# Forward pass of two mixing layers with SiLU-gated feed-forward blocks

A Trainium2 kernel in Tile, and a series of changes to it. Each change is traced through the code, then its result is given.

The kernel keeps a residual stream of 1,024 features by 512 tokens as eight `h` tiles in SBUF and passes it through `even`, `odd` and `ffn`, the last `ffn` call ending in `finish`, which normalises and stores `out`. Most matmuls split each float32 operand into a float32r high part and a remainder, and `mm3` adds three products of the parts in one PSUM tile. In `ffn`, `product` forms the gate and up blocks from seven half-size products whose operands `token_side` and `weight_side` prepare. In `attention`, trip n forms the scores of head n while head n-1, called `prev`, is multiplied with its values; the generators `cmp_probs` and `query_tile` are advanced a little at a time as the steps pass. Every tile belongs to a tag with a fixed number of slots, and the scheduler derives the semaphores and the hand-over of slots from the readers and writers of each tile.

## The inputs

The reference program's inputs, by name, type and shape:

~~~text
x: float32 [1, 512, 1024]
mix_norm: float32 [2, 1024]
ffn_norm: float32 [2, 1024]
final_norm: float32 [1024]
even_w_in: float32 [1, 1024, 4096]
hgrn_lower_bounds: float32 [2, 512]
hgrn_out_norm: float32 [1, 128]
ret_out_norm: float32 [1, 128]
even_w_out: float32 [1, 1024, 1024]
odd_w_in: float32 [1, 1024, 1840]
cmp_pos_k: float32 [1, 32, 64]
cmp_pos_v: float32 [1, 32, 64]
cmp_w1_k: float32 [1, 2048, 64]
cmp_w2_k: float32 [1, 64, 64]
cmp_w1_v: float32 [1, 2048, 64]
cmp_w2_v: float32 [1, 64, 64]
odd_w_out: float32 [1, 1024, 1024]
ffn_w_gate_up: float32 [2, 1024, 5632]
ffn_w_down: float32 [2, 2816, 1024]
~~~

## The kernel

This version passes the check below. Parts that the changes do not touch are left out, as marked.

~~~python
from collections import deque
import numpy as np
import concourse.bacc as bacc
import concourse.bass as bass
import concourse.tile as tile
from concourse import mybir
from concourse.bass_utils import run_bass_kernel_spmd
F32 = mybir.dt.float32
F32R = mybir.dt.float32r
U8 = mybir.dt.uint8
AF = mybir.ActivationFunctionType
ALU = mybir.AluOpType
AX = mybir.AxisListType
PSUM = bass.MemoryType.PSUM
P = 128
T = 512
TH = T // 2
D = 1024
KD = D // P
FH = 2816
NF = FH // P
GROUPS = (2, 4, 4, 4, 4, 4)
WN = 1024
WS = 512
NT = T // P
EPS = 1e-6
NEG = -1e30
NHEAD = 16
START = "x0 f0 x1 x2 x3 f1 x4 q0 x5 x6 q1 x7"
WARM = 10
OUT_ORDER = (0, 4, 1, 5, 2, 6, 3, 7)
BANK_OUT = (0, 3)
OWN_DOWN = (0, 3, 6)
WHOLE = 2
BORROW = (2, 3)
AHEAD = 4
LEVELS = (16, 8, 4, 2, 1)
LOG_DECAY = np.log(1.0 - np.exp2(-5.0 - np.arange(4)))
GAMMA = [[float(np.exp(P * g))] * NT for g in LOG_DECAY]
C_GAIN = 0
C_LB = 40
C_HN = 48
C_RN = 49
C_POS = 50
C_VALID = 82
C_N = 83
class Core:
    def __init__(self, tc, io):
        self.tc, self.nc, self.io = tc, tc.nc, io
        self.turn = 1
    def load(self, ap, parts=1):
        n = ap.shape[1]
        raw = self.wp.tile([P, WN], F32, tag="raw", name="raw", bufs=3)
        for i in range(parts):
            part = slice(i * n // parts, (i + 1) * n // parts)
            self.nc.sync.dma_start(raw[:, part], ap[:, part])
        return raw
    def weight(self, ap, pool=False, parts=1):
        return self.split(self.load(ap, parts), ap.shape[1], pool)
    def split(self, raw, n, pool):
        nc = self.nc
        out = []
        for o in range(0, n, WS):
            m = min(WS, n - o)
            wh = self.wp.tile([P, WS], F32R, tag="wh", name="wh", bufs=7)
            wl = self.wp.tile([P, WS], F32R, tag="wl", name="wl", bufs=7)
            nc.scalar.copy(wh[:, :m], raw[:, o:o + m])
            (nc.gpsimd if pool else nc.vector).tensor_tensor(wl[:, :m], raw[:, o:o + m], wh.bitcast(F32)[:, :m],
                                                             ALU.subtract)
            out.append((wh, wl))
        return out
    def bank(self, i, name):
        return self.psp.tile([P, T], F32, tag=f"m{i % 2}", name=name, bufs=1)
    def mm3(self, ps, ah, al, bh, bl, start, stop, more=False):
        mm = self.nc.tensor.matmul
        mm(ps, ah, bh, start=start, stop=False, skip_group_check=more)
        mm(ps, ah, bl, start=False, stop=False, skip_group_check=more)
        return mm(ps, al, bh, start=False, stop=stop, skip_group_check=more)
    def dense_t(self, ps, w, xs):
        n = len(xs)
        for k, (xh, xl) in enumerate(xs):
            wh, wl = w[k * P // WS]
            c = slice(k * P % WS, k * P % WS + P)
            self.mm3(ps, wh[:, c], wl[:, c], xh, xl, k == 0, k == n - 1)
    def norm_tile(self, k, h, gain, acc):
        nc = self.nc
        g = self.par[:, C_GAIN + 8 * gain + k:C_GAIN + 8 * gain + k + 1]
        xh = self.sp.tile([P, T], F32R, tag="xh", name="xh", bufs=8)
        xl = self.sp.tile([P, T], F32R, tag="xl", name="xl", bufs=8)
        self.split_ins = nc.scalar.activation(xh, h, AF.Identity, scale=g).ins
        nc.vector.scalar_tensor_tensor(xl, h, g, xh.bitcast(F32), ALU.mult, ALU.subtract)
        if acc is not None:
            self.square(k, h, acc)
        return xh, xl
    def square(self, k, h, acc, pool=False):
        nc = self.nc
        if k == 0:
            nc.scalar.activation(acc, h, AF.Square)
        else:
            sq = self.sp.tile([P, T], F32, tag="tmp", name="sq", bufs=2)
            nc.scalar.activation(sq, h, AF.Square)
            (nc.gpsimd if pool else nc.vector).tensor_tensor(acc, acc, sq, ALU.add)
    def rstd(self, ps, n, out, t=None, last=None):
        nc = self.nc
        if t is None:
            t = self.sp.tile([P, T], F32, tag="tmp", name="rt", bufs=2)[:, :ps.shape[1]]
        nc.scalar.activation(t, ps, AF.Ln, bias=self.eps, scale=1.0 / n)
        nc.scalar.activation(out, t, AF.Exp, scale=-0.5)
        nc.vector.scalar_tensor_tensor(t, out, -0.5 / n, out, ALU.mult, ALU.mult)
        nc.vector.scalar_tensor_tensor(t, ps, n * EPS, t, ALU.add, ALU.mult)
        nc.vector.scalar_tensor_tensor(out if last is None else last, t, 1.5, out, ALU.add, ALU.mult)
    def row_rstd(self, acc, ps):
        nc = self.nc
        nc.tensor.matmul(ps, self.ones, acc, start=True, stop=True)
        r = self.sp.tile([P, T], F32, tag="rstd", name="rstd", bufs=1)
        self.rstd(ps, D, r)
        return r
    def token_rstd(self, r, ps):
        nc = self.nc
        for t in range(NT):
            nc.tensor.transpose(ps[:, t * P:(t + 1) * P], r[:, t * P:(t + 1) * P], self.ident)
        rt = self.sp.tile([P, NT], F32, tag="rtok", name="rtok", bufs=2)
        nc.vector.tensor_copy(rt, ps.rearrange("p (t c) -> p t c", c=P)[:, :, 0])
        return rt
    def sigmoid(self, out, nz, e):
        nc = self.nc
        nc.vector.tensor_scalar(e, nz, 44.0, None, ALU.min)
        nc.scalar.activation(e, e, AF.Exp)
        nc.scalar.activation(e, e, AF.Ln, bias=1.0)
        nc.vector.tensor_tensor(e, nz, e, ALU.max)
        nc.scalar.activation(out, e, AF.Exp, scale=-1.0)
    def run(self):
        tc, nc, io = self.tc, self.nc, self.io
        with tc.tile_pool(name="sp", bufs=1) as sp, tc.tile_pool(name="wp", bufs=1) as wp, \
                tc.tile_pool(name="ps", bufs=2, space=PSUM) as psp:
            self.sp, self.wp, self.psp = sp, wp, psp
            self.par = sp.tile([P, C_N], F32, name="par")
            self.ident = sp.tile([P, P], F32, name="ident")
            self.ones = sp.tile([P, P], F32, name="ones")
            self.eps = sp.tile([P, 1], F32, name="eps")
# ... lines 141 to 144 left out
            h = [sp.tile([P, T], F32, tag="h", name="h", bufs=KD) for k in range(KD)]
            self.h = h
            raw = [wp.tile([P, WN], F32, tag="raw", name="raw", bufs=3) for _ in range(2)]
# ... lines 148 to 156 left out
            acc = sp.tile([P, T], F32, tag="acc", name="acc", bufs=1)
# ... lines 158 to 167 left out
            self.ffn(outs, io["oout"], 3, 1, None)
    def residual(self, m, ps, gain, acc):
        nc = self.nc
        nc.vector.tensor_tensor(self.h[m], ps, self.h[m], ALU.add)
        return self.norm_tile(m, self.h[m], gain, acc)
    def cut(self, name, src, n, bufs):
        nc = self.nc
        hi = self.fs.tile([P, n], F32R, tag=name + "h", name=name + "h", bufs=bufs)
        lo = self.fs.tile([P, n], F32R, tag=name + "l", name=name + "l", bufs=bufs)
        nc.scalar.copy(hi, src)
        nc.vector.tensor_tensor(lo, src, hi.bitcast(F32), ALU.subtract)
        return hi, lo
    def token_side(self, m, gain, kept, b):
        nc, fs = self.nc, self.fs
        g = self.par[:, C_GAIN + 8 * gain + m:C_GAIN + 8 * gain + m + 1]
        x = fs.tile([P, T], F32, tag=("g", "s", "xg")[min(m // 2, 2)], name="xg", bufs=2)
        nc.scalar.activation(x, self.h[m], AF.Identity, scale=g)
        lo, hi = x[:, :TH], x[:, TH:]
        tr = lambda: fs.tile([P, TH], F32, tag="tr", name="tr", bufs=7)
        if m < 4:
            b[1].append(self.cut("b1", lo, TH, 4))
            t1 = tr()
            nc.vector.tensor_tensor(t1, hi, lo, ALU.subtract)
            b[5].append(self.cut("t1", t1, TH, 4))
            kept.append(x)
            return
        xh, xl = self.cut("b2", x, T, 4)
        b[2].append((xh[:, :TH], xl[:, :TH]))
        b[3].append((xh[:, TH:], xl[:, TH:]))
        y = kept[m - 4]
        t3, t2, t4 = tr(), tr(), tr()
        nc.vector.tensor_tensor(t3, hi, y[:, TH:], ALU.subtract)
        nc.vector.tensor_tensor(t2, t3, y[:, :TH], ALU.add)
        nc.vector.tensor_tensor(t4, lo, t2, ALU.subtract)
        b[7].append(self.cut("t3", t3, TH, 4))
        b[6].append(self.cut("t2", t2, TH, 4))
        b[4].append(self.cut("t4", t4, TH, 4))
    def weight_side(self, j, layer):
        nc, fs = self.nc, self.fs
        raw = []
        for i in range(2):
            w = self.wp.tile([P, WN], F32, tag="raw", name="raw", bufs=3)
            nc.sync.dma_start(w, self.io["gu"][layer, 2 * j + i])
            raw += [w[:, :WS], w[:, WS:]]
        a11, a12, a21, a22 = raw
        sw = lambda: fs.tile([P, WS], F32, tag="sw", name="sw", bufs=4)
        a = {}
        a[1], = self.split(a11, WS, False)
        a[2], = self.split(a12, WS, False)
        s1, s2, s3, s4 = sw(), sw(), sw(), sw()
        nc.vector.tensor_tensor(s1, a21, a22, ALU.add)
        nc.vector.tensor_tensor(s2, s1, a11, ALU.subtract)
        a[5] = self.cut("s", s1, WS, 5)
        nc.vector.tensor_tensor(s3, a11, a21, ALU.subtract)
        a[6] = self.cut("s", s2, WS, 5)
        nc.vector.tensor_tensor(s4, a12, s2, ALU.subtract)
        a[7] = self.cut("s", s3, WS, 5)
        a[4], = self.split(a22, WS, False)
        a[3] = self.cut("s", s4, WS, 5)
        return a
    def ffn(self, outs, w_out, gain, layer, next_gain):
        tc, nc, io, sp = self.tc, self.nc, self.io, self.sp
        with tc.tile_pool(name="fs", bufs=1) as fs, tc.tile_pool(name="fps", bufs=6, space=PSUM) as fps:
            self.fs = fs
            acc = sp.tile([P, T], F32, tag="acc", name="acc", bufs=1)
            b = {i: [] for i in range(1, 8)}
            kept = []
            for i, m in enumerate(OUT_ORDER):
                ps = self.bank(self.turn + 1 + i // 3, "ps_o") if i in BANK_OUT else \
                    fps.tile([P, T], F32, tag="gu", name="ps_o")
                if i in BORROW:
                    raw = self.load(w_out[m])
                    w = [self.cut("s", raw[:, o:o + WS], WS, 5) for o in range(0, WN, WS)]
                else:
                    w = self.weight(w_out[m])
                if i == BANK_OUT[1] and self.last is not None:
                    with tc.issue_after(self.last):
                        self.dense_t(ps, w, outs)
                else:
                    self.dense_t(ps, w, outs)
                nc.vector.tensor_tensor(self.h[m], ps, self.h[m], ALU.add)
                self.token_side(m, gain, kept, b)
                self.square(m, self.h[m], acc)
            def product(i, a, ps=None):
                new = ps is None
                if new:
                    ps = fps.tile([P, T], F32, tag="gu", name=f"p{i}")[:, :TH]
                ah, al = a[i]
                for k, (bh, bl) in enumerate(b[i]):
                    c = slice(k * P, (k + 1) * P)
                    self.mm3(ps, ah[:, c], al[:, c], bh, bl, new and k == 0, k == 3, not new)
                return ps
            r = None
            out = []
            def down(hid, first, ms, last):
                nonlocal acc
                for m in ms:
                    ps = fps.tile([P, T], F32, tag="gu", name="ps_d") if last and m in OWN_DOWN else self.bank(m, "ps_d")
                    self.dense_t(ps, self.weight(io["dn"][layer, m, :, P * first:P * (first + len(hid))]), hid)
                    if last:
                        out.append(self.residual(m, ps, next_gain, acc))
                    else:
                        nc.vector.tensor_tensor(self.h[m], ps, self.h[m], ALU.add)
            before, first, done = None, 0, 0
            for size in GROUPS:
                hid = []
                for j in range(done, done + size):
                    a = self.weight_side(j, layer)
                    g = fs.tile([P, T], F32, tag="g", name="g", bufs=2)
                    s = fs.tile([P, T], F32, tag="s", name="s", bufs=2)
                    c1, c2, c3 = [fs.tile([P, TH], F32, tag="u", name="u", bufs=4) for _ in range(3)]
                    x = product(1, a)
                    nc.scalar.copy(c1, x)
                    y = product(5, a)
                    product(6, a, x)
                    nc.scalar.copy(c2, x)
                    nc.vector.tensor_tensor(g[:, :TH], product(2, a), c1, ALU.add)
                    if r is None:
                        r = self.row_rstd(acc, self.bank(1, "ps_n"))
                    product(7, a, x)
                    nc.scalar.copy(c3, x)
                    nc.vector.tensor_tensor(s[:, TH:], y, c3, ALU.add)
                    product(3, a, y)
                    nc.vector.tensor_tensor(g[:, TH:], y, c2, ALU.add)
                    product(4, a, x)
                    nc.vector.tensor_tensor(s[:, :TH], x, r[:, :TH], ALU.mult)
                    nc.gpsimd.tensor_tensor(s[:, TH:], s[:, TH:], r[:, TH:], ALU.mult)
                    (nc.vector if j == NF - 1 else nc.gpsimd).tensor_tensor(g, g, r, ALU.mult)
                    silu = nc.scalar.activation(g, g, AF.Silu).ins
                    nc.vector.tensor_tensor(g, s, g, ALU.mult)
                    hh = sp.tile([P, T], F32R, tag="xh", name="hh", bufs=8)
                    hl = sp.tile([P, T], F32R, tag="xl", name="hl", bufs=8)
                    nc.scalar.copy(hh, g)
                    nc.vector.tensor_tensor(hl, g, hh.bitcast(F32), ALU.subtract)
                    hid.append((hh, hl))
                    if before:
                        n = KD // size
# ... lines 305 to 307 left out
            with tc.issue_after(silu):
                tc.keep_in_program_order(nc.scalar.preload_act_table_set("natural_log_exp_and_others"))
            if next_gain is None:
                self.finish(hid, [io["dn"][layer, m, :, P * first:] for m in range(KD)], fps)
                return None, None
            acc = sp.tile([P, T], F32, tag="acc", name="acc", bufs=1)
            down(hid, first, range(KD), True)
            return out, acc
    def finish(self, hid, ws, fps):
        nc, fs, sp, h = self.nc, self.fs, self.sp, self.h
        gain = lambda m: self.par[:, C_GAIN + 32 + m:C_GAIN + 33 + m]
        acc = sp.tile([P, T], F32, tag="acc", name="acc", bufs=1)
        for m in range(WHOLE):
            ps = self.bank(m, "ps_d")
            self.dense_t(ps, self.weight(ws[m]), hid)
            nc.vector.tensor_tensor(h[m], ps, h[m], ALU.add)
            self.square(m, h[m], acc)
            nc.scalar.activation(h[m], h[m], AF.Identity, scale=gain(m))
        w = {m: self.weight(ws[m]) for m in range(WHOLE, KD)}
        for half in range(2):
            c = slice(half * TH, (half + 1) * TH)
            for m in range(WHOLE, KD):
                ps = fps.tile([P, T], F32, tag="gu", name="ps_f")[:, :TH]
                self.dense_t(ps, w[m], [(xh[:, c], xl[:, c]) for xh, xl in hid])
                nc.vector.tensor_tensor(h[m][:, c], ps, h[m][:, c], ALU.add)
                sq = fs.tile([P, TH], F32, tag="u", name="sq", bufs=4)
                nc.scalar.activation(sq, h[m][:, c], AF.Square)
                if m < KD - 1:
                    nc.vector.tensor_tensor(acc[:, c], acc[:, c], sq, ALU.add)
                if m < KD - 2:
                    nc.scalar.activation(h[m][:, c], h[m][:, c], AF.Identity, scale=gain(m))
            pn = self.bank(half, "pn")[:, :TH]
            nc.tensor.matmul(pn, self.ones, acc[:, c], start=True, stop=False)
            nc.tensor.matmul(pn, self.ones, sq, start=False, stop=True)
            r = fps.tile([P, T], F32, tag="gu", name="r")[:, :TH]
            r2 = fs.tile([P, TH], F32, tag="tr", name="r2", bufs=7)
            t = fs.tile([P, TH], F32, tag="tr", name="t", bufs=7)
            self.rstd(pn, D, r2, t, r)
            nc.scalar.copy(r2, r)
            for i in (0, 1, 3, 2):
                o = fs.tile([P, 2, TH], F32, tag="sw" if half else ("g", "s")[i // 2], name="o", bufs=4 if half else 2)
                for j in range(2):
                    m = 2 * i + j
                    if i == 3:
                        nc.vector.scalar_tensor_tensor(o[:, j], h[m][:, c], gain(m), r, ALU.mult, ALU.mult)
                    elif i == 2:
                        nc.gpsimd.tensor_tensor(o[:, j], h[m][:, c], r2, ALU.mult)
                    else:
                        nc.vector.tensor_tensor(o[:, j], h[m][:, c], r, ALU.mult)
                nc.sync.dma_start(self.io["out"][2 * i:2 * i + 2, :, c].rearrange("m p t -> p m t"), o)
    def even(self, xs, acc):
        tc, nc, io, sp = self.tc, self.nc, self.io, self.sp
        with tc.tile_pool(name="es", bufs=1) as es, tc.tile_pool(name="eps", bufs=2, space=PSUM) as ep:
            self.es, self.ep = es, ep
            masks = es.tile([P, len(LEVELS) + 1, P], U8, name="masks")
            scan = es.tile([P, T], F32, name="scan")
            self.dec = es.tile([P, 8 * P + 4], F32, name="dec")
            nc.sync.dma_start(self.dec, io["dec"])
            self.masks, self.scan = masks, scan
            lb = es.tile([P, 4], F32, name="lb")
            oml = es.tile([P, 4], F32, name="oml")
            noml = es.tile([P, 4], F32, name="noml")
# ... lines 370 to 384 left out
            def advance(which, n):
                work = wq[which]
                while n and work:
                    try:
                        next(work[0])
                        n -= 1
                    except StopIteration:
                        work.popleft()
            def proj(col, w=None):
                self.turn ^= 1
                ps = self.bank(self.turn, "ps_e")
                self.dense_t(ps, w or self.weight(io["ein"][col]), xs)
                return ps
# ... lines 398 to 401 left out
            r = self.row_rstd(acc, ep.tile([P, T], F32, tag="pn", name="ps_n"))
            rt = self.token_rstd(r, ep.tile([P, T], F32, tag="pn", name="ps_rt"))
            self.r = r
            def values(src, name):
                v = es.tile([P, NT, T], F32, name=name)
                pss = [self.bank(t, "ps_v") if t < 2 and name != "hv" else
                       ep.tile([P, T], F32, tag="po" if t < 2 else "lv", name="ps_v") for t in range(NT)]
# ... lines 409 to 424 left out
            def rqk(name, col):
                t = es.tile([P, T], F32, tag=name, name=name, bufs=2)
                nc.vector.tensor_tensor(t, proj(col), r, ALU.mult)
                return t
# ... lines 429 to 455 left out
            for i in range(8):
                oh = sp.tile([P, T], F32R, tag="xh", name="oh", bufs=8)
                ol = sp.tile([P, T], F32R, tag="xl", name="ol", bufs=8)
# ... lines 459 to 463 left out
    def etile(self, tag, bufs, dt=F32):
        return self.es.tile([P, T], dt, tag=tag, name=tag, bufs=bufs)
# ... lines 466 to 478 left out
    def hgrn_q(self, hd, ps, st):
        nc = self.nc
        z = self.etile("z", 2)
        e = self.etile("e", 2)
        q = self.etile("hq", 3)
        nc.vector.scalar_tensor_tensor(q, ps, -1.0, self.r, ALU.mult, ALU.mult)
        self.sigmoid(z, q, e)
        nc.vector.scalar_tensor_tensor(q, q, -1.0, z, ALU.mult, ALU.mult)
        st["q", hd] = q
    def gate(self, idx, ps, st):
        nc = self.nc
        z = self.etile("z", 2)
# ... lines 491 to 499 left out
    def hgrn(self, hd, st):
# ... lines 501 to 503 left out
        at = es.tile([P, NT, P], F32, tag="at", name="at", bufs=2)
# ... lines 505 to 520 left out
        for s in (64, 32):
            z = level(s)
            yield
            ps = ep.tile([P, T], F32, tag="lv", name="ps_l")
# ... lines 525 to 532 left out
        for i, s in enumerate(LEVELS + (0,)):
# ... lines 534 to 536 left out
            ps = ep.tile([P, T], F32, tag="lv", name="ps_l")
# ... lines 538 to 549 left out
        qp = es.tile([P, n], F32, tag="qp", name="qp", bufs=2)
        g = es.tile([P, NT], F32, tag="g", name="g", bufs=2)
# ... lines 552 to 561 left out
    def state(self, k, scale, v, hd, decay):
        nc, es, ep = self.nc, self.es, self.ep
        n = T - P
        ps = ep.tile([P, T], F32, tag="lv", name="ps_k")
        for t in range(NT - 1):
            nc.tensor.transpose(ps[:, t * P:(t + 1) * P], k[:, t * P:(t + 1) * P], self.ident)
        kt = es.tile([P, n], F32, tag="kt", name="kt", bufs=2)
# ... lines 569 to 573 left out
        ps = ep.tile([P, T], F32, tag="lv", name="ps_s")
# ... lines 575 to 577 left out
        s = es.tile([P, NT - 1, P], F32, tag="state", name="state", bufs=2)
# ... lines 579 to 583 left out
    def retention(self, hd, st):
# ... lines 585 to 588 left out
        ps = ep.tile([P, T], F32, tag="lv", name="ps_r")
# ... lines 590 to 592 left out
        at = es.tile([P, NT, P], F32, tag="at", name="at", bufs=2)
        nc.vector.tensor_tensor(at, tiles(ps), row(0, NT), ALU.mult)
        qp = es.tile([P, T - P], F32, tag="qp", name="qp", bufs=2)
# ... lines 596 to 599 left out
    def head_out(self, idx, at, qp, v, hd, gain, st):
        nc, es, ep = self.nc, self.es, self.ep
        s = self.s
        po = ep.tile([P, T], F32, tag="po", name="po")
# ... lines 604 to 610 left out
        ss = es.tile([P, NT], F32, tag="ss", name="ss", bufs=2)
        rr = es.tile([P, NT], F32, tag="rr", name="rr", bufs=2)
# ... lines 613 to 619 left out
        pn = ep.tile([P, T], F32, tag="pn", name="pn")
# ... lines 621 to 631 left out
    def odd(self, xs, acc):
        tc, nc, io, sp = self.tc, self.nc, self.io, self.sp
        with tc.tile_pool(name="os", bufs=1) as os_, tc.tile_pool(name="ops", bufs=2, space=PSUM) as op:
            self.os, self.op = os_, op
            vt = [os_.tile([P, NT, 2, P], F32R, name=f"v{br}") for br in "sw"]
            kc = os_.tile([P, 64], F32, name="kc")
            nc.gpsimd.memset(kc, 0.0)
            vc = [os_.tile([P, P], F32R, name=f"vc{g}") for g in range(2)]
            for g in range(2):
                nc.gpsimd.memset(vc[g].bitcast(F32), 0.0)
            kk = [tuple(os_.tile([P, 2, T], F32R, name=f"k{p}{g}") for p in "hl") for g in range(2)]
            v3 = os_.tile([P, 2, 2, P], F32, name="v3")
            nc.gpsimd.memset(v3[:, :, :, 64:], 0.0)
            gates = os_.tile([P, NT, 48], F32, name="gates")
            g3 = gates.rearrange("p t (h b) -> p t h b", b=3)
            def proj(col):
                ps = op.tile([P, T], F32, tag="pt", name="ps_o", bufs=3) if col < 2 else \
                    self.bank(col == 3, "ps_o")
                self.dense_t(ps, self.weight(io["oin"][col], col > 5), xs)
                return ps
            with tc.tile_pool(name="oe", bufs=1) as oe:
                self.oe = oe
                w1 = [oe.tile([P, 8, P], F32, tag="w1", name="w1", bufs=2) for _ in range(2)]
                w2 = os_.tile([64, 2, 64], F32, name="w2")
                for i in range(2):
                    nc.sync.dma_start(w1[i], io["w1"][i])
                nc.sync.dma_start(w2, io["w2"])
                pss = [proj(0), proj(1)]
                pn = op.tile([P, T], F32, tag="po", name="ps_n", bufs=1)
                r = self.row_rstd(acc, pn)
                pss += [proj(2), proj(3)]
                rt = self.token_rstd(r, op.tile([P, T], F32, tag="po", name="ps_rt", bufs=1))
                us = []
                for col, ps in enumerate(pss):
                    z = oe.tile([P, T], F32, tag="z", name="z", bufs=3)
                    nc.vector.tensor_tensor(z, ps, r, ALU.mult)
                    if col < 2:
                        us.append(self.compress(col == 1, z, w1[col]))
                    else:
                        for g in range(2):
                            self.keys(z, g, *[a[:, col - 2] for a in kk[g]])
                pss = [op.tile([P, T], F32, tag="S", name="ps_v", bufs=2) for t in range(2)] + \
                    [op.tile([P, T], F32, tag="po", name="ps_v", bufs=1), self.bank(0, "ps_v")]
                for k in range(KD):
                    (wh, wl), = self.weight(io["otok"][k])
                    xh, xl = xs[k]
                    for t in range(NT):
                        tok = slice(t * P, (t + 1) * P)
                        self.mm3(pss[t][:, :304], xh[:, tok], xl[:, tok], wh[:, :304], wl[:, :304], k == 0, k == 7)
                vv = lambda a: a.rearrange("p (g d) -> p g d", d=64)
                for t in range(NT):
                    v = oe.tile([P, 304], F32, tag="vz", name="vz", bufs=2)
                    nc.scalar.activation(v, pss[t][:, :304], AF.Identity, scale=rt[:, t:t + 1])
                    for i in range(2):
                        src = vv(v[:, i * P:(i + 1) * P])
                        vh, vl = vt[i][:, t, :, :64], vt[i][:, t, :, 64:]
                        nc.scalar.copy(vh, src)
                        nc.vector.tensor_tensor(vl, src, vt[i].bitcast(F32)[:, t, :, :64], ALU.subtract)
                        if t == NT - 1:
                            nc.vector.tensor_copy(v3[:, i, :, :64], src)
                    nc.vector.tensor_scalar(gates[:, t], v[:, 256:304], -1.0, None, ALU.mult)
                ge = os_.tile([P, NT, 48], F32, name="ge")
                self.sigmoid(gates, gates, ge)
                nc.vector.tensor_scalar(g3[:, 0, :, 0], g3[:, 0, :, 0], self.par[:, C_VALID:C_VALID + 1], None, ALU.mult)
            with tc.tile_pool(name="ol", bufs=1) as ol_:
# ... lines 697 to 700 left out
                def query_load():
                    col = next(cols, None)
                    if col is not None:
                        raws.append(self.load(io["oin"][4 + col]))
                def query_tile(step, late=True):
                    raw = raws.popleft()
                    w = self.split(raw, WN, True)
                    query_load()
                    yield
                    ps = self.bank(0, "ps_q") if late else op.tile([P, T], F32, tag="pt", name="ps_q", bufs=3)
                    for k, (xh, xl) in enumerate(xs):
                        wh, wl = w[k // 4]
                        c = slice(k % 4 * P, k % 4 * P + P)
                        self.query_ins = self.mm3(ps, wh[:, c], wl[:, c], xh, xl, k == 0, k == 7).ins
                        if k % step == step - 1:
                            yield
                    z = ol_.tile([P, T], F32, tag="qz", name="qz", bufs=9)
                    nc.vector.scalar_tensor_tensor(z, ps, 0.125, r, ALU.mult, ALU.mult)
                    qz.append(z)
                    yield
# ... lines 721 to 729 left out
                for i, o in enumerate(outs):
                    oh = sp.tile([P, T], F32R, tag="xh", name="oh", bufs=8)
                    ol = sp.tile([P, T], F32R, tag="xl", name="ol", bufs=8)
# ... lines 733 to 736 left out
    def keys(self, z, g, kh, kl):
        nc = self.nc
        own = slice(g * 64, (g + 1) * 64)
        for o in (slice(0, 64), slice(64, P)):
            nc.scalar.copy(kh[o], z[own])
        for o in (slice(0, 64), slice(64, P)):
            nc.vector.tensor_tensor(kl[o], z[own], kh.bitcast(F32)[own], ALU.subtract)
    def compress(self, is_v, z, w1):
        nc, os_, op = self.nc, self.os, self.op
        i = int(is_v)
        x = self.oe.tile([P, 8, 66], F32, tag="cx", name="cx", bufs=1)
        for g in range(2):
            for par in range(2):
                src = z[g * 64:(g + 1) * 64].rearrange("p (c m q) -> p m q c", m=8, q=2)[:, :, par]
                nc.vector.tensor_copy(x[par * 64:(par + 1) * 64, :, g * 32:(g + 1) * 32], src)
        nc.vector.tensor_copy(x[:, :, 64:66], self.par[:, C_POS + 16 * i:C_POS + 16 * i + 16].rearrange(
            "p (m two) -> p m two", two=2))
        ps = op.tile([P, T], F32, tag="pt", name="ps_c", bufs=3)
        for m in range(8):
            nc.tensor.matmul(ps[:, :66], w1[:, m], x[:, m], start=m == 0, stop=m == 7)
        hi = os_.tile([64, 66], F32, tag="chi", name="chi", bufs=1)
        pc = os_.tile([64, 1], F32, tag="cpc", name="cpc", bufs=1)
        u = os_.tile([64, 2, 31], F32, tag="cu", name="cu", bufs=2)
        e = os_.tile([64, 2, 31], F32, tag="ce", name="ce", bufs=1)
        s = os_.tile([64, 2, 31], F32, tag="cs", name="cs", bufs=1)
        n = os_.tile([64, 2, 31], F32, tag="cn", name="cn", bufs=1)
        nc.scalar.copy(hi, ps[64:, :66])
        nc.vector.tensor_tensor(pc, ps[:64, 64:65], hi[:, 65:66], ALU.add)
        nc.vector.scalar_tensor_tensor(u, ps[:64, :64].rearrange("p (g c) -> p g c", c=32)[:, :, :31], pc,
                                       hi[:, :64].rearrange("p (g c) -> p g c", c=32)[:, :, 1:], ALU.add, ALU.add)
        nc.vector.tensor_scalar(n, u, -1.0, None, ALU.mult)
        self.sigmoid(s, n, e)
        nc.vector.tensor_tensor(u, u, s, ALU.mult)
        return u
    def compress_out(self, is_v, u, w2, kc, vc):
        nc, os_, op = self.nc, self.os, self.op
        ps2 = op.tile([P, T], F32, tag="pt", name="ps_c2", bufs=3)
# ... lines 774 to 780 left out
        v = os_.tile([31, P], F32, tag="cvv", name="cvv", bufs=1)
        vh = os_.tile([31, P], F32R, tag="cvh", name="cvh", bufs=1)
        vl = os_.tile([31, P], F32R, tag="cvl", name="cvl", bufs=1)
# ... lines 784 to 791 left out
    def attention(self, qz, outs, kk, kc, vt, vc, v3, gates, query_tile):
        nc, pool, op = self.nc, self.ol, self.op
        g3 = gates.rearrange("p t (h b) -> p t h b", b=3)
        S_STEPS = ((3, (0,)), (2, (0,)), (1, (0,)), (0, (0, 1)), (3, (1,)), (2, (1,)), (1, (1,)), None)
        V_STEPS = ((0, 0), (0, 1), (0, 2), None, (1, 0), (1, 1), (1, 2), None)
        idle = iter(())
        def start(n):
            pr, g = n // 2, n % 2
            z = qz[pr]
            h = {"n": n, "g": g, "pr": pr, "p": {}}
            q = pool.tile([P, T], F32R, tag="q", name="q", bufs=3)
            own, other = slice(g * 64, g * 64 + 64), slice(64 - g * 64, P - g * 64)
            nc.gpsimd.tensor_scalar(q[own], z[own], 1.0, 0.0, ALU.mult, ALU.add)
            nc.gpsimd.tensor_tensor(q[other], z[own], q.bitcast(F32)[own], ALU.subtract)
            h["q"] = q
            h["bias"] = pool.tile([P, T], F32, tag="bias", name="bias", bufs=2)
            nc.sync.dma_start(h["bias"], self.io["bias"][g * 8 + pr])
            h["mx"] = pool.tile([P, NT, 2], F32, tag="mx", name="mx", bufs=3)
            h["sm"] = pool.tile([P, NT, 2], F32, tag="sm", name="sm", bufs=3)
            return h
        def s_mm(h, step):
            t, br = step
            n = P * (t + 1)
            kh, kl = kk[h["g"]]
            qq = h["q"][:, t * P:(t + 1) * P]
            ps = self.bank(1, "ps_s") if t == 1 else op.tile([P, T], F32, tag="S", name="ps_s", bufs=2)
            h["dst"] = dst = ps[:, :len(br) * n].rearrange("p (b k) -> p b k", b=len(br))
            ks = slice(br[0], br[-1] + 1)
            nc.tensor.matmul(dst, qq, kh[:, ks, :n], start=True, stop=False)
            nc.tensor.matmul(dst, qq, kl[:, ks, :n], start=False, stop=True)
        def s_max(h, step):
            t, br = step
            n = P * (t + 1)
            for b in br:
                p = pool.tile([P, n], F32, tag=f"p{t}", name="p", bufs=4)
                nc.vector.tensor_tensor_reduce(p, h["dst"][:, b - br[0]], h["bias"][:, T - n:], -1.0, 3e38, ALU.add,
                                               ALU.min, h["mx"][:, t, b:b + 1])
                h["p"][b, t] = p
        def s_exp(h, step):
            t, br = step
            for b in br:
                p = h["p"][b, t]
                nc.scalar.activation(p, p, AF.Exp, bias=h["mx"][:, t, b:b + 1], scale=-1.0,
                                     accum_out=h["sm"][:, t, b:b + 1])
        def scale(h, b):
            sm = h["sm"][:, :, b]
            nc.vector.reciprocal(sm, sm)
            nc.vector.tensor_tensor(sm, sm, g3[:, :, h["g"] * 8 + h["pr"], 1 + b], ALU.mult)
            for t in range(NT):
                p = h["p"][b, t]
                nc.gpsimd.tensor_scalar(p, p, h["sm"][:, t, b:b + 1], 1.0, ALU.mult, ALU.mult)
        def v_tr(h, step):
            b, c = step
            h["pt"] = pt = op.tile([P, T], F32, tag="pt", name="pt", bufs=3)
            o = 0
            for cc in (c,) if c < 2 else (2, 3):
                for t in range(cc, NT):
                    nc.tensor.transpose(pt[:, o:o + P], h["p"][b, t][:, cc * P:(cc + 1) * P], self.ident)
                    o += P
        def v_hi(h, step):
            b, c = step
            n = T - P * c
            ph = pool.tile([P, n], F32R, tag=f"ph{c}", name="ph", bufs=2)
            nc.scalar.copy(ph, h["pt"][:, :n])
            h["v", step] = [ph]
        def v_lo(h, step):
            b, c = step
            n = T - P * c
            ph, = h["v", step]
            pl = pool.tile([P, n], F32R, tag=f"pl{c}", name="pl", bufs=2)
            nc.vector.tensor_tensor(pl, h["pt"][:, :n], ph.bitcast(F32), ALU.subtract)
            h["v", step].append(pl)
            if c == 2:
                pf = pool.tile([P, P], F32, tag="pf", name="pf", bufs=2)
                nc.vector.tensor_copy(pf, h["pt"][:, n:n + P])
                h["v", step].append(pf)
        def v_mm(h, step):
            b, c = step
            if step == (0, 0):
                h["po"] = op.tile([P, T], F32, tag="po", name="po", bufs=1)
                own = slice(64 * (h["pr"] % 2), 64 * (h["pr"] % 2) + 64)
                for i, p in enumerate(cmp[h["pr"] // 2]):
                    nc.tensor.matmul(h["po"], vc[h["g"]][own], p[own], start=i == 0, stop=False)
            parts = h.pop(("v", step))
            for p in parts[:2]:
                nc.tensor.matmul(h["po"][:, c * P:], vt[b][:, c, h["g"]], p, start=False, stop=False)
            if c == 2:
                self.last = nc.tensor.matmul(h["po"][:, 3 * P:], v3[:, b, h["g"]], parts[2], start=False,
                                             stop=b == 1).ins
        def finish(h):
            po, g = h["po"], h["g"]
            if g == 0:
                outs.append(pool.tile([P, T], F32, tag="qz", name="o", bufs=9))
            own = slice(64 * g, 64 * g + 64)
            o2 = self.sp.tile([P, T], F32, tag="tmp", name="o2", bufs=2)
            o = outs[h["pr"]][own]
            nc.scalar.copy(o, po[:64])
            nc.scalar.copy(o2[own], po[64:])
            nc.gpsimd.tensor_tensor(o, o, o2[own], ALU.add)
        def cmp_probs(quad):
            ps = op.tile([P, T], F32, tag="S", name="ps_cs", bufs=2)
            cb = self.sp.tile([P, T], F32, tag="acc", name="cb", bufs=1)
            nc.sync.dma_start(cb, self.io["cbias"][quad])
            for t in range(NT):
                for j in range(2):
                    nc.tensor.matmul(ps[:, t * P + j * 64:t * P + j * 64 + 64], qz[2 * quad + j][:, t * P:(t + 1) * P],
                                     kc, start=True, stop=True)
                if t % 2:
                    yield
            s = pool.tile([P, T], F32, tag="cs4", name="cs4", bufs=1)
            m = pool.tile([P, 16], F32, tag="cm", name="cm", bufs=2)
            w = pool.tile([P, 16], F32, tag="cw", name="cw", bufs=2)
            v3_ = lambda a: a.rearrange("p (n c) -> p n c", c=32)
            bc = lambda a: a.unsqueeze(2).broadcast_to([P, 16, 32])
            nc.vector.tensor_tensor(s, ps, cb, ALU.add)
            nc.vector.tensor_reduce(m, v3_(s), AX.X, ALU.max)
            yield
            nc.vector.tensor_tensor(v3_(s), v3_(s), bc(m), ALU.subtract)
            nc.scalar.activation(s, s, AF.Exp)
            yield
            nc.vector.tensor_reduce(w, v3_(s), AX.X, ALU.add)
            nc.vector.reciprocal(w, w)
            gv = gates.rearrange("p t (g r b) -> p t r g b", g=2, b=3)[:, :, 2 * quad:2 * quad + 2, :, 0]
            nc.vector.tensor_tensor(w.rearrange("p (t r g) -> p t r g", t=NT, r=2),
                                    w.rearrange("p (t r g) -> p t r g", t=NT, r=2), gv, ALU.mult)
            nc.vector.tensor_tensor(v3_(s), v3_(s), bc(w), ALU.mult)
            yield
            pt = op.tile([P, T], F32, tag="pt", name="pt_c", bufs=3)
            for t in range(NT):
                nc.tensor.transpose(pt[:, t * P:(t + 1) * P], s[:, t * P:(t + 1) * P], self.ident)
            ph = pool.tile([P, T], F32R, tag="pch", name="pch", bufs=1)
            pl = pool.tile([P, T], F32R, tag="pcl", name="pcl", bufs=1)
            nc.scalar.copy(ph, pt)
            yield
            nc.vector.tensor_tensor(pl, pt, ph.bitcast(F32), ALU.subtract)
            cmp[quad] = ph, pl
            yield
        cmp = {}
        cur, prev = start(0), None
        side = cmp_probs(0)
        fill = idle
        for n in range(18):
            if n % 2 == 0 and n // 2 + AHEAD < 8:
                for _ in fill:
                    pass
                fill = query_tile(1)
            if n % 4 == 3 and n < 15:
                side = cmp_probs((n + 1) // 4)
            nxt = None
            for i in range(8):
                ss = S_STEPS[i] if cur else None
                vs = V_STEPS[i] if prev else None
                pv = V_STEPS[i - 1] if i and prev else None
                if vs:
                    v_tr(prev, vs)
# ... lines 947 to 957 left out
                if i == 4 and cur:
                    scale(cur, 0)
                if i == 6 and cur:
                    scale(cur, 1)
                if i == 7 and prev:
                    finish(prev)
                if i == 5 and n + 1 < 16:
                    nxt = start(n + 1)
                next(side, None)
                if i % 2 == 1:
                    next(fill, None)
            prev, cur = cur, nxt
def _cols(w):
    k, m = w.shape
    return w.reshape(k // P, P, m // P, P).transpose(2, 1, 0, 3).reshape(m // P, P, k)
def _rows(w, per):
    k, n = w.shape
    return w.reshape(k // (P * per), per, P, n).transpose(0, 2, 1, 3).reshape(k // (P * per), P, per * n)
def _tiles(v):
    return v.reshape(-1, P).T
def _arrays(i):
# ... lines 979 to 996 left out
    out["oout"] = _cols(wo)
    def w1(w):
        w = w.reshape(2, 8, 2, 64, 64)
        return w.transpose(2, 3, 1, 0, 4).reshape(P, 8, P)
# ... lines 1001 to 1010 left out
    out["scan"] = np.tile((np.arange(T) % P != 0).astype(f), (P, 1))
# ... lines 1012 to 1019 left out
    for g in LOG_DECAY:
        dec.append(np.where(rel >= 0, np.exp(np.maximum(rel, 0) * g), 0.0) * P ** -0.5)
        dec.append(np.tile(np.exp((np.arange(P) + 1) * g) * P ** -0.5, (P, 1)))
# ... lines 1023 to 1038 left out
def kernel(**inputs):
    arrays = _arrays(inputs)
    nc = bacc.Bacc("TRN2", target_bir_lowering=False, num_devices=1)
    io = {k: nc.dram_tensor(f"in_{k}", v.shape, mybir.dt.from_np(v.dtype), kind="ExternalInput").ap()
          for k, v in arrays.items()}
    io["out"] = nc.dram_tensor("out", (KD, P, T), F32, kind="ExternalOutput").ap()
    with tile.TileContext(nc, schedule_with_timeline_sim=True) as tc:
        Core(tc, io).run()
    res = run_bass_kernel_spmd(nc, [{f"in_{k}": v for k, v in arrays.items()}], core_ids=[0])
    o = np.asarray(res.results[0]["out"])
    return np.ascontiguousarray(o.reshape(D, T).T).reshape(1, T, D)
~~~

## The check

Each version is built for the chip and then run in the instruction-level simulator with its race detector on. The run must end, and the outputs must be finite and agree with the reference within bounds. A version can fail by a data race (a PSUM bank conflict among them), a semaphore race, a deadlock, NaN or inf, wrong values, a read of memory that it has not written, or a refusal by the build. The simulator fills memory that was never written with NaN and refuses most reads of bytes that still belong to an earlier tile. Tile gives a tile its slot at its first write; tiles of one tag take their slots in the order in which the code first writes them, while other ready work may be reordered; a deadlock over slots is found when the kernel is built.

## Change 1, to the kernel above

~~~diff
--- before.py
+++ after.py
@@ -935,8 +935,8 @@
                 for _ in fill:
                     pass
                 fill = query_tile(1)
-            if n % 4 == 3 and n < 15:
-                side = cmp_probs((n + 1) // 4)
+            if n % 4 == 2 and n < 12:
+                side = cmp_probs((n + 2) // 4)
             nxt = None
             for i in range(8):
                 ss = S_STEPS[i] if cur else None
@@ -963,7 +963,8 @@
                     finish(prev)
                 if i == 5 and n + 1 < 16:
                     nxt = start(n + 1)
-                next(side, None)
+                if i % 2 == 0 or n == 0:
+                    next(side, None)
                 if i % 2 == 1:
                     next(fill, None)
             prev, cur = cur, nxt
~~~

The change starts `cmp_probs` for quads 1 to 3 one head earlier and, after head 0, advances it on even steps only. Two things are to be checked: whether the slots of `pch`, `pcl`, `pt` and `S` can be handed over without a cycle of waits, and whether `qz[2 * quad + 1]` exists before `cmp_probs` reads it and `cmp[quad]` before `v_mm` does.

`cmp_probs` takes seven `next` calls: the third empties `ps_cs`, the sixth fills `pt_c` and copies it to `ph`, the seventh sets `cmp[quad]`. Quad 1, started in trip 2, makes its sixth call in trip 3, step 2. Its copy waits for the one `pch` slot, and the subtraction after it for the one `pcl` slot, until head 3's matmuls in trip 4, where head 3 is `prev`. Those need the `po` slot from head 2's `finish`, and head 2's transposes use the two `pt` slots that `pt_c` leaves. The `S` slot beside `ps_cs` serves the score tiles. Nothing there needs quad 1's tiles, so no circle closes.

Fills in trips 0, 2, 4 and 6 append four of eight `qz` tiles, so four precede the loop and `qz[3]` exists in trip 2. `qz[5]` is drained in trip 4, and `qz[7]` comes with the tenth call, in trip 8; quads 2 and 3 start in trips 6 and 10. `cmp[1]` to `cmp[3]` are set in trips 3, 7 and 11 and first read in trips 5, 9 and 13.

Verdict: it passes the check.

Result: the version passed the check.

## Change 2, to the kernel above

~~~diff
--- before.py
+++ after.py
@@ -869,9 +869,7 @@
             b, c = step
             if step == (0, 0):
                 h["po"] = op.tile([P, T], F32, tag="po", name="po", bufs=1)
-                own = slice(64 * (h["pr"] % 2), 64 * (h["pr"] % 2) + 64)
-                for i, p in enumerate(cmp[h["pr"] // 2]):
-                    nc.tensor.matmul(h["po"], vc[h["g"]][own], p[own], start=i == 0, stop=False)
+                nc.tensor.matmul(h["po"], vc[h["g"]], cmp[h["pr"]], start=True, stop=False)
             parts = h.pop(("v", step))
             for p in parts[:2]:
                 nc.tensor.matmul(h["po"][:, c * P:], vt[b][:, c, h["g"]], p, start=False, stop=False)
@@ -919,12 +917,14 @@
             pt = op.tile([P, T], F32, tag="pt", name="pt_c", bufs=3)
             for t in range(NT):
                 nc.tensor.transpose(pt[:, t * P:(t + 1) * P], s[:, t * P:(t + 1) * P], self.ident)
-            ph = pool.tile([P, T], F32R, tag="pch", name="pch", bufs=1)
-            pl = pool.tile([P, T], F32R, tag="pcl", name="pcl", bufs=1)
-            nc.scalar.copy(ph, pt)
+            own = [slice(0, 64), slice(64, P)]
+            ps = [pool.tile([P, T], F32R, tag="pch", name="pch", bufs=3) for _ in range(2)]
+            for j in range(2):
+                nc.scalar.copy(ps[j][own[j]], pt[own[j]])
             yield
-            nc.vector.tensor_tensor(pl, pt, ph.bitcast(F32), ALU.subtract)
-            cmp[quad] = ph, pl
+            for j in range(2):
+                nc.vector.tensor_tensor(ps[j][own[1 - j]], pt[own[j]], ps[j].bitcast(F32)[own[j]], ALU.subtract)
+                cmp[2 * quad + j] = ps[j]
             yield
         cmp = {}
         cur, prev = start(0), None
~~~

The change stores each pair's compressed probabilities as one tile, high part in its own 64 partitions and remainder in the other 64, and replaces two matmuls in `v_mm` with one. Two things are to be checked: whether both partition halves of `vc[g]` hold the same rows, and whether three `pch` slots suffice for the order in which `cmp` tiles are written and last read.

In the kernel above, `own` makes even pairs multiply `vc[g]` rows 0 to 63 and odd pairs rows 64 to 127. The transposes put pair j's 64 columns on partitions 64j onward in the same inner order, so both pairs mean the same compressed keys, and that passing kernel requires both halves to hold the same rows. One matmul over 128 partitions therefore adds high part times `vc[g]` and remainder times `vc[g]`, the two terms of the old loop. The copy fills `own[j]` and the subtraction fills `own[1 - j]`, so all 128 partitions are written.

Quad 1's two tiles are first written in trip 3, step 5. Pair 0 was last read by head 1 in trip 2; pair 1 is still needed by head 3 in trip 4. One old tile and two new ones fill three slots. In trips 7 and 11 pairs 3 and 5 are likewise the only old tiles alive. `cmp[2 * quad + j]` is set in trips 3, 7 and 11, ahead of its readers from trips 5, 9 and 13.

Verdict: it passes the check.

Result: the version passed the check.

## Change 3, to the kernel above

This one passes the check and is taken as given; later changes start from it.

~~~diff
--- before.py
+++ after.py
@@ -256,6 +256,20 @@
                 for k, (bh, bl) in enumerate(b[i]):
                     c = slice(k * P, (k + 1) * P)
                     self.mm3(ps, ah[:, c], al[:, c], bh, bl, new and k == 0, k == 3, not new)
+                return ps
+            def plain(j):
+                ps = [fps.tile([P, T], F32, tag="gu", name="ps_g") for _ in range(2)]
+                ws = [self.weight(io["gu"][layer, 2 * j + i]) for i in range(2)]
+                for i, m in enumerate(OUT_ORDER):
+                    c = slice(m % 4 * P, m % 4 * P + P)
+                    for p, w in zip(ps, ws):
+                        wh, wl = w[m // 4]
+                        if m < 4:
+                            u = slice(m % 2 * TH, m % 2 * TH + TH)
+                            self.mm3(p[:, :TH], wh[:, c], wl[:, c], *b[1][m], i == 0, False, True)
+                            self.mm3(p[:, TH:], wh[:, c], wl[:, c], *[t[:, u] for t in b[0][m // 2]], i == 0, False, True)
+                        else:
+                            self.mm3(p, wh[:, c], wl[:, c], *b[8][m - 4], False, i == KD - 1, True)
                 return ps
             r = None
             out = []
~~~

## Change 4, on top of change 3

~~~diff
--- before.py
+++ after.py
@@ -186,12 +186,17 @@
         tr = lambda: fs.tile([P, TH], F32, tag="tr", name="tr", bufs=7)
         if m < 4:
             b[1].append(self.cut("b1", lo, TH, 4))
+            c = slice(m % 2 * TH, m % 2 * TH + TH)
+            uh, ul = b[0][m // 2]
+            nc.scalar.copy(uh[:, c], hi)
+            nc.vector.tensor_tensor(ul[:, c], hi, uh.bitcast(F32)[:, c], ALU.subtract)
             t1 = tr()
             nc.vector.tensor_tensor(t1, hi, lo, ALU.subtract)
             b[5].append(self.cut("t1", t1, TH, 4))
             kept.append(x)
             return
         xh, xl = self.cut("b2", x, T, 4)
+        b[8].append((xh, xl))
         b[2].append((xh[:, :TH], xl[:, :TH]))
         b[3].append((xh[:, TH:], xl[:, TH:]))
         y = kept[m - 4]
@@ -210,34 +215,35 @@
             nc.sync.dma_start(w, self.io["gu"][layer, 2 * j + i])
             raw += [w[:, :WS], w[:, WS:]]
         a11, a12, a21, a22 = raw
-        sw = lambda: fs.tile([P, WS], F32, tag="sw", name="sw", bufs=4)
+        sw = lambda: fs.tile([P, WS], F32, tag="sw", name="sw", bufs=3)
         a = {}
         a[1], = self.split(a11, WS, False)
         a[2], = self.split(a12, WS, False)
         s1, s2, s3, s4 = sw(), sw(), sw(), sw()
         nc.vector.tensor_tensor(s1, a21, a22, ALU.add)
         nc.vector.tensor_tensor(s2, s1, a11, ALU.subtract)
-        a[5] = self.cut("s", s1, WS, 5)
+        a[5] = self.cut("s", s1, WS, 6)
         nc.vector.tensor_tensor(s3, a11, a21, ALU.subtract)
-        a[6] = self.cut("s", s2, WS, 5)
+        a[6] = self.cut("s", s2, WS, 6)
         nc.vector.tensor_tensor(s4, a12, s2, ALU.subtract)
-        a[7] = self.cut("s", s3, WS, 5)
+        a[7] = self.cut("s", s3, WS, 6)
         a[4], = self.split(a22, WS, False)
-        a[3] = self.cut("s", s4, WS, 5)
+        a[3] = self.cut("s", s4, WS, 6)
         return a
     def ffn(self, outs, w_out, gain, layer, next_gain):
         tc, nc, io, sp = self.tc, self.nc, self.io, self.sp
         with tc.tile_pool(name="fs", bufs=1) as fs, tc.tile_pool(name="fps", bufs=6, space=PSUM) as fps:
             self.fs = fs
             acc = sp.tile([P, T], F32, tag="acc", name="acc", bufs=1)
-            b = {i: [] for i in range(1, 8)}
+            b = {i: [] for i in range(9)}
+            b[0] = [tuple(fs.tile([P, WS], F32R, tag="s" + p, name="u" + p, bufs=6) for p in "hl") for _ in range(2)]
             kept = []
             for i, m in enumerate(OUT_ORDER):
                 ps = self.bank(self.turn + 1 + i // 3, "ps_o") if i in BANK_OUT else \
                     fps.tile([P, T], F32, tag="gu", name="ps_o")
                 if i in BORROW:
                     raw = self.load(w_out[m])
-                    w = [self.cut("s", raw[:, o:o + WS], WS, 5) for o in range(0, WN, WS)]
+                    w = [self.cut("s", raw[:, o:o + WS], WS, 6) for o in range(0, WN, WS)]
                 else:
                     w = self.weight(w_out[m])
                 if i == BANK_OUT[1] and self.last is not None:
@@ -286,27 +292,31 @@
             for size in GROUPS:
                 hid = []
                 for j in range(done, done + size):
-                    a = self.weight_side(j, layer)
                     g = fs.tile([P, T], F32, tag="g", name="g", bufs=2)
                     s = fs.tile([P, T], F32, tag="s", name="s", bufs=2)
-                    c1, c2, c3 = [fs.tile([P, TH], F32, tag="u", name="u", bufs=4) for _ in range(3)]
-                    x = product(1, a)
-                    nc.scalar.copy(c1, x)
-                    y = product(5, a)
-                    product(6, a, x)
-                    nc.scalar.copy(c2, x)
-                    nc.vector.tensor_tensor(g[:, :TH], product(2, a), c1, ALU.add)
-                    if r is None:
+                    if j == 0:
+                        gate, up = plain(j)
                         r = self.row_rstd(acc, self.bank(1, "ps_n"))
-                    product(7, a, x)
-                    nc.scalar.copy(c3, x)
-                    nc.vector.tensor_tensor(s[:, TH:], y, c3, ALU.add)
-                    product(3, a, y)
-                    nc.vector.tensor_tensor(g[:, TH:], y, c2, ALU.add)
-                    product(4, a, x)
-                    nc.vector.tensor_tensor(s[:, :TH], x, r[:, :TH], ALU.mult)
-                    nc.gpsimd.tensor_tensor(s[:, TH:], s[:, TH:], r[:, TH:], ALU.mult)
-                    (nc.vector if j == NF - 1 else nc.gpsimd).tensor_tensor(g, g, r, ALU.mult)
+                        nc.vector.tensor_tensor(g, gate, r, ALU.mult)
+                        nc.vector.tensor_tensor(s, up, r, ALU.mult)
+                    else:
+                        a = self.weight_side(j, layer)
+                        c1, c2, c3 = [fs.tile([P, TH], F32, tag="u", name="u", bufs=4) for _ in range(3)]
+                        x = product(1, a)
+                        nc.scalar.copy(c1, x)
+                        y = product(5, a)
+                        product(6, a, x)
+                        nc.scalar.copy(c2, x)
+                        nc.vector.tensor_tensor(g[:, :TH], product(2, a), c1, ALU.add)
+                        product(7, a, x)
+                        nc.scalar.copy(c3, x)
+                        nc.vector.tensor_tensor(s[:, TH:], y, c3, ALU.add)
+                        product(3, a, y)
+                        nc.vector.tensor_tensor(g[:, TH:], y, c2, ALU.add)
+                        product(4, a, x)
+                        nc.vector.tensor_tensor(s[:, :TH], x, r[:, :TH], ALU.mult)
+                        nc.gpsimd.tensor_tensor(s[:, TH:], s[:, TH:], r[:, TH:], ALU.mult)
+                        (nc.vector if j == NF - 1 else nc.gpsimd).tensor_tensor(g, g, r, ALU.mult)
                     silu = nc.scalar.activation(g, g, AF.Silu).ins
                     nc.vector.tensor_tensor(g, s, g, ALU.mult)
                     hh = sp.tile([P, T], F32R, tag="xh", name="hh", bufs=8)
@@ -359,7 +369,8 @@
             self.rstd(pn, D, r2, t, r)
             nc.scalar.copy(r2, r)
             for i in (0, 1, 3, 2):
-                o = fs.tile([P, 2, TH], F32, tag="sw" if half else ("g", "s")[i // 2], name="o", bufs=4 if half else 2)
+                o = fs.tile([P, 2, TH], F32, tag=(("g", "s"), ("xg", "sw"))[half][i // 2], name="o",
+                            bufs=3 if half and i > 1 else 2)
                 for j in range(2):
                     m = 2 * i + j
                     if i == 3:
~~~

The change computes hidden tile 0 of each `ffn` with `plain`, adds `b[0]` and `b[8]`, and resizes or reassigns the `s`, `sw` and output slots. Two things are to be checked: whether the partial sums in both halves of each `ps_g` bank survive the start flags that `plain` sets, and whether the `sh`, `sl` and `sw` slots are freed in the order their tiles are written.

At i = 0, `plain` runs `mm3` on `p[:, :TH]` and then on `p[:, TH:]`, both with start `i == 0`. Both halves lie in one 2 KiB bank of 512 float32 columns. The Trainium skill's page "PSUM — Partial Sum Buffer" states that a matmul with the first flag clears the written bits of the whole bank on its quadrants, and that a matmul without it overwrites where the bit is clear. The left half's matmuls set the bits of columns 0 to 255; the right half's start clears them. At i = 1, m = 4 writes all of `p` with start False: columns 256 to 511 accumulate, columns 0 to 255 are overwritten. Tile m = 0, 128 of 1,024 terms, is lost there in gate and up.

The slots hold: `b[0]` takes two of six `sh` and `sl` slots and the borrowed cuts four, which `dense_t` frees for `weight_side`. `s4` is first written after the cut of `s1`, so three `sw` slots serve.

Tokens 0 to 255 therefore get a wrong hidden tile 0 in each `ffn`.

Verdict: it gives wrong values.

Result: the version gave wrong values.

~~~text
output 0 (1, 512, 1024): relative error 8.966e-02 (under 2e-2 is asked for); farthest at (0, 101, 439): -9.98921012878418 for -4.41520881652832
~~~
